# A change to a kernel

A Trainium2 kernel in Tile. Each change is traced through the code before it is run; then its result is given, and at the end why.

## The inputs

From the reference program:

~~~python
D_MODEL = 2048
BATCH = 1
SEQ = 256
DEPTH = 2
CHUNK = 64
Q_BLOCK = 128
N_MIXERS = 2
N_ATTN = (DEPTH + 1) // 2
N_RWKV = DEPTH // 2
DA_HEADS = 8
DA_HEAD_DIM = D_MODEL // DA_HEADS // 2
DA_V_DIM = 2 * DA_HEAD_DIM
ROT_DIM = DA_HEAD_DIM // 4
ROPE_THETA = 500000.0
DA_SUBLN_EPS = 1e-5
RW_HEAD = 64
RW_HEADS = D_MODEL // RW_HEAD
LORA_DECAY = 96
LORA_A = 96
LORA_GATE = 256
GN_EPS = 64e-5
FFN = 4 * D_MODEL
EPS = 1e-6
NEG_INF = -1e30
kernel_name = "hybrid_diffattn_rwkv7_sqrelu_stream"
_drawn_inputs = setup_inputs
def setup_inputs(seed: int = 0) -> dict:
    key = jax.random.key(seed)
    ks = iter(jax.random.split(key, 48))
    f32 = jnp.float32
    def nrm(shape, scale):
        return jax.random.normal(next(ks), shape, f32) * scale
    def gain(shape):
        return 1.0 + 0.02 * jax.random.normal(next(ks), shape, f32)
    D = D_MODEL
    sd = D ** -0.5
    return {
        "x": nrm((BATCH, SEQ, D), 1.0),
        "g_pre_mix": gain((DEPTH, D)),
        "g_post_mix": gain((DEPTH, D)),
        "g_pre_ffn": gain((DEPTH, D)),
        "g_post_ffn": gain((DEPTH, D)),
        "ffn_w1": nrm((DEPTH, D, FFN), sd),
        "ffn_w2": nrm((DEPTH, FFN, D), FFN ** -0.5),
        "da_wq": nrm((N_ATTN, D, 2 * DA_HEADS * DA_HEAD_DIM), sd),
        "da_wk": nrm((N_ATTN, D, 2 * DA_HEADS * DA_HEAD_DIM), sd),
        "da_wv": nrm((N_ATTN, D, DA_HEADS * DA_V_DIM), sd),
        "da_wo": nrm((N_ATTN, DA_HEADS * DA_V_DIM, D), sd),
        "da_lambda": nrm((N_ATTN, 4, DA_HEAD_DIM), 0.1),
        "da_subln": gain((N_ATTN, DA_V_DIM)),
        "rw_mix": jax.random.uniform(next(ks), (N_RWKV, 6, D), f32),
        "rw_wr": nrm((N_RWKV, D, D), sd),
        "rw_wk": nrm((N_RWKV, D, D), sd),
        "rw_wv": nrm((N_RWKV, D, D), sd),
        "rw_wo": nrm((N_RWKV, D, D), sd),
        "rw_w0": jax.random.uniform(next(ks), (N_RWKV, D), f32, -6.0, -1.0),
        "rw_w1": nrm((N_RWKV, D, LORA_DECAY), sd),
        "rw_w2": nrm((N_RWKV, LORA_DECAY, D), 0.1 * LORA_DECAY ** -0.5),
        "rw_a0": nrm((N_RWKV, D), 0.1),
        "rw_a1": nrm((N_RWKV, D, LORA_A), sd),
        "rw_a2": nrm((N_RWKV, LORA_A, D), 0.1 * LORA_A ** -0.5),
        "rw_g1": nrm((N_RWKV, D, LORA_GATE), sd),
        "rw_g2": nrm((N_RWKV, LORA_GATE, D), LORA_GATE ** -0.5),
        "rw_kk": 0.85 + 0.05 * jax.random.normal(next(ks), (N_RWKV, D), f32),
        "rw_ka": gain((N_RWKV, D)),
        "rw_rk": nrm((N_RWKV, RW_HEADS, RW_HEAD), 0.1),
        "rw_lnx_g": gain((N_RWKV, D)),
        "rw_lnx_b": nrm((N_RWKV, D), 0.01),
    }
def setup_inputs(seed=0):
    import zlib
    import numpy as np
    out = dict(_drawn_inputs(seed))
    spreads = {}
    factors = {'g_pre_ffn': 2.836,
     'g_post_ffn': 3.187,
     'da_subln': 8.956,
     'rw_w1': 8.0,
     'rw_w2': 8.0,
     'rw_lnx_g': 45.592,
     'rw_lnx_b': 64.0,
     'g_post_mix': 2.849,
     'rw_a0': 3.927,
     'rw_a1': 4.36,
     'rw_a2': 4.276,
     'rw_ka': 2.841,
     'rw_rk': 3.976}
    for name, (base, spread) in spreads.items():
        noise = np.random.default_rng([zlib.crc32(name.encode()), seed]).standard_normal(out[name].shape)
        drawn = base * np.exp(spread * noise) if base else spread * noise
        out[name] = __import__('jax').numpy.asarray(drawn.astype(out[name].dtype))
    for name, factor in factors.items():
        out[name] = (out[name] * factor).astype(out[name].dtype)
    return out
~~~

## The kernel

This version passes the check below. Parts that the changes do not touch are left out, as marked.

~~~python
import math
from contextlib import ExitStack, contextmanager
import numpy as np
import concourse.bass as bass
import concourse.tile as tile
from concourse import mybir
from concourse._compat import with_exitstack
F32 = mybir.dt.float32
F32R = mybir.dt.float32r
I32 = mybir.dt.int32
AF = mybir.ActivationFunctionType
ALU = mybir.AluOpType
AX = mybir.AxisListType
PSUM = bass.MemoryType.PSUM
D = 2048
S = 256
P = 128
KT = D // P
FFN = 4 * D
EPS = 1e-6
SUBLN_EPS = 1e-5
GN_EPS = 64e-5
HD = 128
ROT = 32
RAW = 4
DECAY_C = math.exp(-0.5)
VECS = ["gm0", "gm1", "gf0", "gf1", "mix0", "mix1", "mix2", "mix3", "mix4", "mix5", "w0", "a0", "kk", "ka", "rk", "lng", "lnb"]
class Kern:
    def __init__(self, ctx, tc, a, upto):
# ... lines 30 to 32 left out
        self.cp = ctx.enter_context(tc.tile_pool(name="const", bufs=1))
        self.wp = ctx.enter_context(tc.tile_pool(name="wts", bufs=1))
        self.sm = ctx.enter_context(tc.tile_pool(name="small", bufs=1))
        top = ctx.enter_context(tc.tile_pool(name="top", bufs=1, side="right"))
        self.top = top.tile([P, 120], F32, name="top")
        self.pp = None
        vec = self.cp.tile([P, len(VECS), KT], F32, name="vec")
        nc.scalar.dma_start(vec, a["vec"])
        self.vec = {n: vec[:, i, :] for i, n in enumerate(VECS)}
        self.ident = self.cp.tile([P, P], F32, name="ident")
        nc.gpsimd.dma_start(self.ident, a["c_id"])
        self.ones = self.cp.tile([P, P], F32, name="ones")
        nc.gpsimd.memset(self.ones, 1.0)
        V_ = self.vec
        half = self.cp.tile([P, 5, KT], F32, name="halfv")
# ... lines 48 to 58 left out
    def banks(self, ctx, name, **roles):
        self.pp = ctx.enter_context(self.tc.tile_pool(name=name, bufs=1, space=PSUM))
        self.roles = roles
    def ps(self, role):
        return self.pp.tile([P, 512], F32, name="ps_" + role, tag=role, bufs=self.roles[role])
    def shifted(self, pool, name, o=448):
        t = pool.tile([P, 1024 + 128], F32R, name=name)
        return t[:, o // 4:o // 4 + 1024].rearrange("p (k t) -> p k t", k=4)
    def small(self, n, name):
        return self.sm.tile([P, n], F32, name=name, tag="sm", bufs=48)
    def fetch(self, dram, eng=None):
        self.ahead.append(self._unit(dram, eng))
    def unit(self, dram):
        if not self.ahead:
            self.fetch(self.plan.pop(0) if self.plan else dram)
        u = self.ahead.pop(0)
        if self.plan and not self.hold:
            self.fetch(self.plan.pop(0))
        return u
    def _unit(self, dram, eng=None):
        out = []
        for src in self.raw(dram):
            out.append(self.pair())
            self.parts(*out[-1], src, slice(0, 1024), eng)
        return out
    def pair(self):
        return tuple(self.wp.tile([P, 1024], F32R, name="w" + y, tag="w" + y, bufs=4) for y in ("hi", "lo"))
    def parts(self, hi, lo, src, x, eng=None):
        self.nc.scalar.copy(hi[:, x], src[:, x])
        (eng or self.nc.vector).tensor_tensor(lo[:, x], src[:, x], hi[:, x].bitcast(F32), op=ALU.subtract)
    def raw(self, dram):
        out = []
        for x in range(0, dram.shape[-1], 1024):
            w = min(1024, dram.shape[-1] - x)
            raw = self.wp.tile([P, 1024], F32, name="raw", tag="raw", bufs=RAW)[:, :w]
            self.nc.sync.dma_start(raw, dram[:, x:x + w])
            out.append(raw)
        return out
# ... lines 97 to 117 left out
    def rms_scale(self, ss, n, width, eps, name, parts=1):
        if parts > 1:
            s1 = self.small(1, name + "_s")
            self.nc.vector.tensor_reduce(s1, ss, axis=AX.X, op=ALU.add)
            ss = s1
        v = self.small(n, name + "_v")
        self.nc.vector.tensor_scalar(v, ss, 1.0 / width, eps, op0=ALU.mult, op1=ALU.add)
        return self.rsqrt(v, n, name)
    def row(self, pool, dram, tag="row", bufs=1, width=D):
        r = pool.tile([P, width], F32, name=tag, tag=tag, bufs=bufs)
        self.nc.sync.dma_start(r, dram.partition_broadcast(P))
        return r
    def gains(self, pool, dram):
        def load(c, queue=self.nc.gpsimd):
            g = pool.tile([P, 512], F32, name="gpost", tag="gpost", bufs=2)
            queue.dma_start(g, dram[c * 512:c * 512 + 512].partition_broadcast(P))
            return g
        self.gain = {c: load(c, self.nc.sync) for c in range(2)}
        self.load_gain = load
    def beside(self, gen, delay=0):
        job = [delay, gen]
        if delay < 0:
            job[0] = next(gen)
        self.side.append(job)
        return job
    def tick(self):
        for job in list(self.side):
            job[0] -= 1
            if job[0] < 0:
                try:
                    job[0] += 1 + next(job[1])
                except StopIteration:
                    self.side.remove(job)
    def finish(self, *jobs):
        while any(j in self.side for j in jobs):
            self.tick()
    def wait(self, done):
        while not done():
            self.tick()
    def after(self, done):
        while not done():
            yield 0
    def mm_a(self, ps, XH, XL, unit, kt0, first, last, ts=range(2), x=slice(0, 512)):
        nc = self.nc
        for t in ts:
# ... lines 163 to 175 left out
    def mm_b(self, ps, XH, XL, unit, kt0, first, last):
        for m in range(2):
            for half in range(2):
                e = self.mm_bh(ps, XH, XL, unit[half], kt0 // 4 + half, m, first and half == 0, last and half == 1)
                self.tick()
        return e
    def kick(self):
        if not self.due:
            return []
        self.due = False
        with self.behind(self.done):
            return [self.nc.tensor.matmul(self.ps("d")[:, :8], lhsT=self.ident, rhs=self.ident[:, :8], start=True, stop=True)]
    def mm_bh(self, ps, XH, XL, half, c, m, first, last, ks=range(4)):
        nc = self.nc
        wh, wl = (w.rearrange("p (k c) -> p k c", k=4) for w in half)
        cl = slice(m * P, (m + 1) * P)
        for k in ks:
            xh, xl = XH[c][:, k, :], XL[c][:, k, :]
            with self.behind(*self.kick()):
                nc.tensor.matmul(ps[m], lhsT=wh[:, k, cl], rhs=xh, start=first and k == 0, stop=False)
            nc.tensor.matmul(ps[m], lhsT=wh[:, k, cl], rhs=xl, start=False, stop=False)
            e = nc.tensor.matmul(ps[m], lhsT=wl[:, k, cl], rhs=xh, start=False, stop=last and k == 3)
        return e
    def proj_b(self, w, XH, XL, evac, panels=range(8), roles=("mm",), kicks=()):
        for pn in panels:
            self.due = pn in kicks
            ps = [self.ps(roles[pn % len(roles)])[:, :S] for _ in range(2)]
            for u in range(2):
                self.done = self.mm_b(ps, XH, XL, self.unit(w[pn, u]), 8 * u, u == 0, u == 1)
            for m in range(2):
                evac(pn * 2 + m, ps[m])
    def open_x(self, ctx, name, side):
        self.xp = ctx.enter_context(self.tc.tile_pool(name=name, bufs=1, side=side))
        return [self.xp.tile([P, 2, 512], F32, name=f"{name}{c}") for c in range(4)]
    def open_acc(self, ctx, name):
        ap = ctx.enter_context(self.tc.tile_pool(name=name, bufs=1, side="right"))
        self.acc = [ap.tile([P, 2, 512], F32, name=f"{name}{c}") for c in range(4)]
    def square(self, src, ss, scale=1.0):
        junk = self.xp.tile([P, 512], F32, name="junk", tag="junk")[:, :src.shape[-1]]
        return self.nc.scalar.activation(junk, src, AF.Square, scale=scale, accum_out=ss)
    def rms(self, src, t):
        ss = self.small(4, "ss")
        for c in range(4):
            self.sqi = self.square(src[c][:, t, :], ss[:, c:c + 1])
        return self.rms_scale(ss, 1, D, EPS, "pre", 4)
    def spread(self, rs, tmp, role, bufs=1):
        nc = self.nc
        pb = self.ps(role)[:, :S]
        for t in range(2):
            nc.tensor.transpose(pb[:, t * P:(t + 1) * P], rs[t].to_broadcast([P, P]), self.ident)
        return pb
    def gained(self, hi, lo, src, g):
        return (self.nc.scalar.activation(hi, src, AF.Copy, scale=g),
                self.nc.vector.scalar_tensor_tensor(lo, src, g, hi.bitcast(F32), op0=ALU.mult, op1=ALU.subtract))
    @contextmanager
    def behind(self, *ins):
        with ExitStack() as ctx:
            for i in ins:
                ctx.enter_context(self.tc.issue_after(i.ins))
            yield
    def acc_add(self, c, ps, first):
        nc, acc = self.nc, self.acc[c]
        for t in range(2):
            if first:
                nc.scalar.copy(acc[:, t, :], ps[t])
            else:
                nc.vector.tensor_tensor(acc[:, t, :], ps[t], acc[:, t, :], op=ALU.add)
    def acc_last(self, c, ps, xs=None, tmp=None):
        for t in range(2):
            self.acc_tail(c, t, slice(0, 512), ps[t], xs, tmp)
    def acc_tail(self, c, t, x, ps, xs, tmp):
        nc, at = self.nc, self.acc[c][:, t, x]
# ... lines 248 to 263 left out
        if xs:
            junk = tmp.tile([P, 512], F32, name="junkv", tag="junkv", bufs=1)[:, x]
            e = nc.vector.scalar_tensor_tensor(junk, xt, 2.0 / D, at, op0=ALU.mult, op1=ALU.mult, accum_out=xa)
            self.tails[t] = e, self.square(at, aa, D ** -0.5)
    def rms_ahead(self, t):
        nc, r, n = self.nc, self.post[t], self.got[t]
        xx, xa, aa = (self.small(1, "mom1") for _ in range(3))
        for dst, src in zip((xx, xa, aa), self.mom[t]):
            nc.vector.tensor_reduce(dst, src[:, :n], axis=AX.X, op=ALU.add)
        nc.vector.tensor_scalar_add(xx, xx, EPS)
        v = self.small(1, "pre_v")
        nc.vector.tensor_scalar(v, aa, r, xa, op0=ALU.mult, op1=ALU.add)
        nc.vector.tensor_scalar(v, v, r, xx, op0=ALU.mult, op1=ALU.add)
        nc.vector.tensor_scalar_max(v, v, EPS)
        return self.rsqrt(v, 1, "pre")
    def postnorm(self, xs, after=None, ahead=False):
# ... lines 280 to 287 left out
        dg = []
        def part(ps, n, src, right, first, last):
            for t in range(2):
                for k in range(2):
                    x = slice((2 * (n % 2) + k) * P, (2 * (n % 2) + k + 1) * P)
                    nc.tensor.matmul(ps[:, k, t * P:(t + 1) * P], lhsT=src[n // 2][:, t, x], rhs=right[t],
                                     start=first and t + k == 0, stop=last and t + k == 2)
        def turn(n, role):
            ps = self.ps(role).rearrange("p (k t) -> p k t", k=2)
            part(ps, n, xs, [self.ident] * 2, True, False)
            def finish():
                if not dg:
                    for t in range(2):
                        dg.append(self.xp.tile([P, P], F32, name=f"dgp{t}"))
                        self.dgi = nc.vector.tensor_scalar_mul(dg[t], self.ident, rs[t])
                part(ps, n, acc, dg, False, True)
                return ps
            return finish
        def diagonals(t, room):
            both = self.small(1, "both")
            nc.vector.tensor_tensor(both, rs[t], self.next[t], op=ALU.mult)
            dg.append(self.xp.tile([P, P], F32, name=f"dgp{t}"))
            dg.append(room)
            for d, sc in zip(dg[-2:], (self.next[t], both)):
                self.dgi = nc.vector.tensor_scalar_mul(d, self.ident, sc)
        def scaled(ps, n, t):
            for k in range(2):
                x = slice((2 * (n % 2) + k) * P, (2 * (n % 2) + k + 1) * P)
                for y, src in enumerate((xs, acc)):
                    nc.tensor.matmul(ps[:, k, t * P:(t + 1) * P], lhsT=src[n // 2][:, t, x], rhs=dg[2 * t + y],
                                     start=t + k + y == 0, stop=t + k + y == 3)
        def turned(n, role):
            ps = self.ps(role).rearrange("p (k t) -> p k t", k=2)
            for t in range(2):
                for k in range(2):
                    x = slice((2 * (n % 2) + k) * P, (2 * (n % 2) + k + 1) * P)
                    nc.tensor.transpose(ps[:, k, t * P:(t + 1) * P], xs[n // 2][:, t, x], self.ident)
            return ps
        def update(c, t, aside=False):
            if aside:
                nc.scalar.activation(acc[c][:, t, :], acc[c][:, t, :], AF.Copy, scale=rs[t])
                return nc.gpsimd.tensor_tensor(xs[c][:, t, :], acc[c][:, t, :], xs[c][:, t, :], op=ALU.add)
            return nc.vector.scalar_tensor_tensor(xs[c][:, t, :], acc[c][:, t, :], rs[t], xs[c][:, t, :],
                                                  op0=ALU.mult, op1=ALU.add)
        return turn, turned, update, after, (diagonals, scaled)
    def attention(self, xs):
        nc, a, tc = self.nc, self.a, self.tc
        with ExitStack() as ctx:
            ac = ctx.enter_context(tc.tile_pool(name="at_c", bufs=1))
            vp = ctx.enter_context(tc.tile_pool(name="at_v", bufs=1))
            tmp = ctx.enter_context(tc.tile_pool(name="at_t", bufs=2))
            xhl = ctx.enter_context(tc.tile_pool(name="at_x", bufs=1))
            qkv = ctx.enter_context(tc.tile_pool(name="at_q", bufs=10))
            XH, XL = [], []
            xt = [vp.tile([P, 4, S], F32, name="xt", tag="v", bufs=4) for _ in range(4)]
# ... lines 343 to 345 left out
            for c in range(4):
                XH.append(self.shifted(xhl, f"xh{c}"))
                XL.append(self.shifted(xhl, f"xl{c}"))
                raw = self.wp.tile([P, 1024], F32, name="raw", tag="raw", bufs=RAW)
# ... lines 350 to 363 left out
            cst = ac.tile([P, 768], F32, name="cst")
            amask, rc, rsn = cst[:, 0:256], cst[:ROT, 256:512], cst[:ROT, 512:768]
            RB = ac.tile([P, S], F32, name="rb")
            rs, rq, due = [], [], []
            def scales():
                for t in range(2):
                    rs.append(self.rms(xs, t))
                    rq.append(self.small(1, "rq"))
                    nc.vector.tensor_scalar_mul(rq[t], rs[t], HD ** -0.5)
                nc.vector.tensor_copy(RB, self.spread(rs, tmp, "b"))
            def swapped(t):
                sw = tmp.tile([ROT, 4, S], F32, name="sw", tag="sw", bufs=1)
                nc.gpsimd.dma_start(sw[0:ROT // 2], t[ROT // 2:ROT])
                nc.gpsimd.dma_start(sw[ROT // 2:ROT], t[0:ROT // 2])
                return t, sw
            def rope(t, sw):
                bc = [ROT, 4, S]
                nc.vector.tensor_tensor(t[:ROT], t[:ROT], rc.unsqueeze(1).to_broadcast(bc), op=ALU.mult)
                nc.vector.tensor_tensor(sw, sw, rsn.unsqueeze(1).to_broadcast(bc), op=ALU.mult)
                nc.vector.tensor_tensor(t[:ROT], t[:ROT], sw, op=ALU.add)
            QK = [[qkv.tile([P, 4, S], F32, name=f"{n}{c}", tag="qk") for n in "qk"] for c in range(4)]
            Q, K = ([x[i] for x in QK] for i in range(2))
            def ev_q(m, ps):
                nc.scalar.copy(Q[m // 4][:, m % 4, :], ps)
                if m == 1:
                    nc.sync.dma_start(cst, a["c_at"])
                if m % 4 == 3:
                    due.append(swapped(Q[m // 4]))
                    nc.sync.dma_start(xs[m // 4], xv[m // 4])
                if m % 4 == 1 and due:
                    rope(*due.pop())
            def ev_k(m, ps):
                if not rs:
                    scales()
                e = nc.vector.tensor_tensor(K[m // 4][:, m % 4, :], ps, RB, op=ALU.mult)
                if m % 4 == 1:
                    with tc.issue_after(e.ins):
                        rope(*due.pop())
                if m % 4 == 3:
                    due.append(swapped(K[m // 4]))
# ... lines 404 to 409 left out
            pr = ac.tile([P, 2, 128], F32, name="pr")
# ... lines 411 to 420 left out
            V, OH, OL = [], [], []
            for c in range(4):
# ... lines 423 to 425 left out
                v = vp.tile([P, 2, 512], F32, name="v", tag="v", bufs=4)
# ... lines 427 to 431 left out
                OH.append(qkv.tile([P, 4, S], F32R, name="oh", tag="qk"))
                OL.append(qkv.tile([P, 4, S], F32R, name="ol", tag="qk"))
# ... lines 434 to 436 left out
            self.gains(ctx.enter_context(tc.tile_pool(name="at_g", bufs=1, side="right")), a["gpost"][0])
# ... lines 438 to 446 left out
    def attn_pair(self, j, qb, Q, K, V, OH, OL, amask, rq, nlam, gsub, tmp):
# ... lines 448 to 454 left out
        s = tmp.tile([P, 2, S], F32, name="s", tag="s")[:, :, :ke]
# ... lines 456 to 466 left out
        pd = tmp.tile([P, S], F32, name="pd", tag="pd")[:, :ke]
# ... lines 468 to 473 left out
        pdT = tmp.tile([P, S], F32, name="pdT", tag="pdT")[:, :ke]
# ... lines 475 to 481 left out
        junk = tmp.tile([P, 256], F32, name="junk2", tag="pd2")
# ... lines 483 to 485 left out
        on = tmp.tile([P, 256], F32, name="on", tag="on")
        nc.vector.scalar_tensor_tensor(on, po, rs, gsub, op0=ALU.mult, op1=ALU.mult)
# ... lines 488 to 492 left out
        dst = (slice(None), slice(b0, b0 + 2), slice(qb * P, (qb + 1) * P))
# ... lines 494 to 496 left out
    def ffn(self, i, xs, fin, store=None):
        nc, a, tc = self.nc, self.a, self.tc
        w1, w2 = a["ffn1"][i], a["ffn2"][i]
        with ExitStack() as ctx:
            pool = ctx.enter_context(tc.tile_pool(name=f"ff{i}", bufs=8))
            tmp = ctx.enter_context(tc.tile_pool(name=f"ff{i}_t", bufs=2))
            xhl = ctx.enter_context(tc.tile_pool(name=f"ff{i}_x", bufs=1))
            XH, XL = ([self.shifted(xhl, f"fx{y}{c}") for c in range(4)] for y in "hl")
# ... lines 505 to 534 left out
            RB = xhl.tile([P, S], F32, name="frb")
# ... lines 536 to 541 left out
            for fb in range(4):
                UH, UL = [], []
                def evac(m, ps):
                    m = m % 16
                    if m % 4 == 0:
                        UH.append(pool.tile([P, 4, S], F32R, name="uh", tag="pan"))
                        UL.append(pool.tile([P, 4, S], F32R, name="ul", tag="pan"))
                    r = tmp.tile([P, S], F32, name="r", tag="r", bufs=3)
                    nc.vector.scalar_tensor_tensor(r, ps, 0.0, RB, op0=ALU.max, op1=ALU.mult)
                    nc.vector.tensor_tensor(r, r, r, op=ALU.mult)
                    nc.scalar.copy(UH[-1][:, m % 4, :], r)
                    nc.vector.tensor_tensor(UL[-1][:, m % 4, :], r, UH[-1][:, m % 4, :].bitcast(F32), op=ALU.subtract)
# ... lines 554 to 558 left out
                if fb == 3:
                    self.gains(ctx.enter_context(tc.tile_pool(name=f"ff{i}_g", bufs=1, side="right")), a["gpostf"][i])
# ... lines 561 to 590 left out
    def rwkv(self, xs, fin, xctx, pctx):
        nc, a, tc = self.nc, self.a, self.tc
        outer = ExitStack()
        pool = outer.enter_context(tc.tile_pool(name="rw", bufs=1))
        self.tri = pool.tile([P, P], F32, name="tri")
        nc.gpsimd.dma_start(self.tri, a["c_rw"][:, 0:P])
        V_ = self.vec
        self.HG = tuple(pool.tile([P, 2, S], F32R, name=f"hg{y}") for y in "hl")
        self.PL = [pool.tile([P, 4, 4], F32, name=f"PL{g}") for g in range(4)]
        self.bon = [pool.tile([P, 2, 8], F32, name=f"bon{g}") for g in range(4)]
        dr = outer.enter_context(tc.tile_pool(name="rwd", bufs=1, space=bass.MemoryType.DRAM))
        xd = [dr.tile([P, 2, 512], F32, name=f"xd{c}") for c in range(4)]
        self.kbd = [dr.tile([P, 4, 4, 64], F32, name=f"kbd{c}") for c in range(8)]
        self.ard = [dr.tile([P, 8, 2, 64], F32, name=f"ard{c}") for c in range(8)]
        self.md = [dr.tile([P, 32, 32], F32, name=f"md{i}") for i in range(2)]
        self.ttd = [dr.tile([P, 32, 32], F32, name=f"ttd{i}") for i in range(2)]
        self.tnd = [dr.tile([64, 32, 32], F32, name=f"tnd{i}") for i in range(2)]
        def split(hi, lo, src, eng=nc.vector):
            nc.scalar.copy(hi, src)
            eng.tensor_tensor(lo, src, hi.bitcast(F32), op=ALU.subtract)
        kctx, vctx, mctx = ExitStack(), ExitStack(), ExitStack()
        with ExitStack() as kc:
            rp = kc.enter_context(tc.tile_pool(name="rr", bufs=1))
            cst = rp.tile([P, 880], F32, name="rcst")
# ... lines 615 to 618 left out
            self.HW, self.HA = (tuple(rp.tile([P, 1, S], F32R, name=f"h{x}{y}") for y in "hl") for x in "wa")
            R = [rp.tile([P, 4, S], F32, name=f"r{c}") for c in range(4)]
            mix = kc.enter_context(tc.tile_pool(name="rmix", bufs=8))
            with ExitStack() as ctx:
                lt = ctx.enter_context(tc.tile_pool(name="rp_l", bufs=2))
                xp = ctx.enter_context(tc.tile_pool(name="rp_x", bufs=1))
                pj = ctx.enter_context(tc.tile_pool(name="rp", bufs=1))
                XX = [xp.tile([P, 4, S], F32, name=f"xx{c}") for c in range(4)]
                HN = [pj.tile([P, 4, S + 1], F32, name=f"hnT{c}") for c in range(4)]
                tmp = ctx.enter_context(tc.tile_pool(name="rp_t", bufs=6))
# ... lines 629 to 631 left out
                def ev_r(m, ps):
                    nc.scalar.copy(R[m // 4][:, m % 4, :], ps)
                def mixed(i, c):
                    m = tmp.tile([P, 4, S], F32, name="m", tag="m")
                    for k in range(4):
                        nc.vector.scalar_tensor_tensor(m[:, k, :], XX[c][:, k, :], V_[f"mix{i}"][:, 4 * c + k:4 * c + k + 1],
                                                       HN[c][:, k, 1:], op0=ALU.mult, op1=ALU.add)
                    return m
                def pair(mp, tag):
                    return tuple([mp.tile([P, 4, S], F32R, name=f"m{y}", tag=tag, bufs=8) for _ in range(4)] for y in "hl")
                def mixed_split(i, mp, tag, eng=nc.vector):
                    MH, ML = pair(mp, tag)
                    for c in range(4):
                        split(MH[c], ML[c], mixed(i, c), eng)
                    return MH, ML
                def lora(i, w, n, hid):
                    M = [mixed(i, c) for c in range(4)]
# ... lines 649 to 656 left out
                    for m in range(n):
                        t = lt.tile([P, S], F32, name="t", tag="t")
# ... lines 659 to 664 left out
                MH, ML = pair(mix, "mix")
# ... lines 666 to 669 left out
                def half(pn, c, *ins):
                    hl = self.pair()
                    with self.behind(*ins):
                        self.parts(*hl, raws[pn][c % 2], slice(0, 1024))
                    un[pn, c] = hl
                half(0, 0)
                dgr = lt.tile([P, S], F32, name="dgr", tag="t")
# ... lines 677 to 679 left out
                def bank(n):
                    tiles.append(self.ps(roles[n]).rearrange("p (k t) -> p k t", k=2))
# ... lines 682 to 688 left out
                def ev_h(n):
                    for k in range(2):
                        kt = 2 * n + k
                        nc.scalar.activation(HN[n // 2][:, kt % 4, 1:], tiles[n][:, k, :], AF.Copy, scale=gm[:, kt:kt + 1])
                ev_h(0)
                for c in range(4):
                    m = tmp.tile([P, 4, S], F32, name="m", tag="m")
# ... lines 696 to 749 left out
                xvp = vctx.enter_context(tc.tile_pool(name="rxv", bufs=1, side="right"))
# ... lines 751 to 753 left out
                VH, VL = mixed_split(3, xvp, "xv")
# ... lines 755 to 759 left out
                MH, ML = mixed_split(2, mix, "mix")
            inv = vctx.enter_context(tc.tile_pool(name="rinv", bufs=1, side="right"))
            tmp = kc.enter_context(tc.tile_pool(name="rk_t", bufs=1))
            kcur = [None]
            def ev_k(m, ps):
                g, q = m // 4, (m // 2) % 2
                if m % 2 == 0:
                    kcur[0] = tmp.tile([P, 2, S], F32, name="kr", tag="kr")
                nc.scalar.copy(kcur[0][:, m % 2, :], ps)
                if m % 2 == 1:
                    ops.append(self.beside(self.scan_operands(g, q, tmp, R[g][:, 2 * q:2 * q + 2, :], kcur[0]), -1))
            v0 = inv.tile([P, 2, 512], F32, name="v0")
            ops, done = [], set()
            def inverses():
                for part in range(2):
                    yield from self.after(lambda: len(ops) >= 4 * part + 4 and not any(o in self.side for o in ops[:4 * part + 4]))
                    yield 3
                    yield from self.inverse_blocks(part, inv)
                    done.add(("inv", part))
            un = [[] for _ in range(8)]
            def load(pn):
                l2 = self.raw(a["l2"][pn // 2, 0][:, 512 * (pn % 2):512 * (pn % 2) + 512])[0]
                un[pn] += [tmp.tile([P, 512], F32R, name=f"l2{y}", tag=f"l2{y}") for y in "hl"]
                split(un[pn][0], un[pn][1], l2)
                yield 0
# ... lines 785 to 796 left out
            def vpanel(c):
                ps = [self.ps("a") for _ in range(2)]
                for g in range(4):
                    self.mm_a(ps, VH, VL, self.unit(a["rwv"][g, c]), 4 * g, g == 0, g == 3)
                def evac(v):
                    for t in range(2):
                        nc.scalar.copy(v[:, t, :], ps[t])
                    V.append(v)
                    done.add(("v", c))
                return evac
            V = []
# ... lines 808 to 810 left out
        ld = outer.enter_context(tc.tile_pool(name="rs_l", bufs=1))
        sp = outer.enter_context(tc.tile_pool(name="rs", bufs=1))
        self.mid = None
        pre, OH, OL = {}, {}, {}
        G = {}
        def pres():
            for g in range(4):
                yield from self.after(lambda: g < 1 or ("kbt", g - 1) in done)
                yield from self.after(lambda: g < 2 or ("chain", g - 2) in done)
                pre[g] = yield from self.scan_pre(g, ld, sp)
                done.add(("pre", g))
        def emit(g, t, o):
            if g not in OH:
                OH[g] = self.mid.tile([P, 4, S], F32R, name="roh", tag="oT", bufs=6)
                OL[g] = self.mid.tile([P, 4, S], F32R, name="rol", tag="oT", bufs=6)
            split(OH[g][:, :, t * P:(t + 1) * P], OL[g][:, :, t * P:(t + 1) * P], o)
            live.remove((g, t))
            done.add(("out", g, t))
# ... lines 829 to 831 left out
                def gate():
                    yield from self.after(lambda: g == 0 or ("norm", g - 1, 1) in done)
                    yield from self.gate(g, sp, G[g])
                    done.add(("gate", g))
# ... lines 836 to 844 left out
        def chains():
            for g in range(4):
                yield from self.after(lambda: ("pre", g) in done and ("v", g) in done and ("inv", g // 2) in done)
                yield from self.scan_chain(g, sp, pre[g], V[g], lambda *x: self.beside(norm(*x)), done)
                done.add(("chain", g))
# ... lines 850 to 853 left out
        for c in range(1, 4):
            vpanel(c)(sp.tile([P, 2, 512], F32, name="v", tag="v", bufs=3))
        self.wait(lambda: ("inv", 1) in done and ("norm", 0, 1) in done)
        vctx.close()
        self.mid = mid = mctx.enter_context(tc.tile_pool(name="rm", bufs=1, side="right"))
        self.acc = [mid.tile([P, 2, 512], F32, name=f"racc{c}") for c in range(4)]
        for h in held:
            emit(*h)
        def wo(g):
            self.wait(lambda: ("out", g, 0) in done and ("out", g, 1) in done)
            for c in range(4):
                ps = [self.ps("a" if g < 2 or c % 2 else "mm") for _ in range(2)]
                X = [{g: x[g]} for x in (OH, OL)]
                self.mm_a(ps, *X, self.unit(a["rwo"][g, c]), 4 * g, True, True)
                if g < 3:
                    self.acc_add(c, ps, g == 0)
                else:
                    self.acc_last(c, ps)
            done.add(("wo", g))
# ... lines 873 to 881 left out
        def after():
            mctx.close()
            self.acc = None
        return xs, lambda: self.postnorm(xs, after)
    def decays(self, g, q, tmp, rq, un):
        nc, V_ = self.nc, self.vec
        self.op = {}
        def T2(name, bufs=1):
            self.op[name] = tmp.tile([P, 2, S], F32, name=name, tag=name, bufs=bufs)
            return self.op[name]
# ... lines 892 to 913 left out
        ar = self.op["ar"] = tmp.tile([P, 8, 2, 64], F32, name="ar", tag="AR", bufs=2)
        nc.vector.tensor_tensor(ar[:, :, 1, :], rq.rearrange("p i (c t) -> p (i c) t", t=64),
                                Pc.rearrange("p i (c t) -> p (i c) t", t=64), op=ALU.mult)
        k1 = T2("k1", 1)
        for i in range(2):
            kt = 4 * g + 2 * q + i
            nc.vector.tensor_scalar(k1[:, i, :], tha[:, i, :], V_["kah"][:, kt:kt + 1], V_["kac"][:, kt:kt + 1],
                                    op0=ALU.mult, op1=ALU.add)
    def scan_operands(self, g, q, tmp, rq, kq):
        nc, V_ = self.nc, self.vec
        def T2(name, bufs=1):
            return tmp.tile([P, 2, S], F32, name=name, tag=name, bufs=bufs)
        tha, Pc, iP, k1, ar = (self.op[n] for n in ("tha", "Pc", "iP", "k1", "ar"))
        kk0 = T2("kk0", 2)
        for i in range(2):
            kt = 4 * g + 2 * q + i
            nc.scalar.activation(kk0[:, i, :], kq[:, i, :], AF.Copy, scale=V_["kk"][:, kt:kt + 1])
        nc.vector.tensor_tensor(k1, k1, kq, op=ALU.mult)
        sq = T2("cs")
        nc.scalar.activation(sq, kk0, AF.Square)
        kb = tmp.tile([P, 4, 4, 64], F32, name="kb", tag="KB", bufs=2)
        def c4(x):
            return x.rearrange("p i (b c t) -> p (i b) c t", b=2, c=2)
        def c8(x):
            return x.rearrange("p i (c t) -> p (i c) t", t=64)
        rk = T2("rk")
        for i in range(2):
            kt = 4 * g + 2 * q + i
# ... lines 942 to 947 left out
        pb = pst[:, 8:16].rearrange("p (t h) -> p t h", t=2)
        for src, dst in ((sq, pn), (rk, pb)):
            for t in range(2):
                for i in range(2):
                    nc.tensor.matmul(dst[:, t, :], lhsT=src[:, i, t * P:(t + 1) * P], rhs=self.ind[:, i, :],
                                     start=i == 0, stop=i == 1)
        nc.scalar.copy(self.bon[g][:, :, 4 * q:4 * q + 4], pb)
        n2 = self.small(8, "n2")
        nc.vector.tensor_scalar_max(n2, pst[:, 0:8], 1e-24)
        rnx = tmp.tile([P, 512], F32, name="rnx", tag="rnx")
# ... lines 958 to 975 left out
        for i in range(2):
            for c in range(4):
                for e in range(2):
                    x = slice(64 * e, 64 * e + 64)
                    nc.tensor.matmul(ps[x, i, c, :], lhsT=kb[x, 2 * i + c // 2, 1 + c % 2, :], rhs=ar[x, 4 * i + c, 0, :],
                                     start=True, stop=True)
        ms = tmp.tile([P, 8, 64], F32, name="ms", tag="ms")
        nc.scalar.copy(ms, ps.rearrange("p i c t -> p (i c) t"))
        for e in range(2):
            for blk in range(2):
                p0 = 64 * e + 32 * blk
                row = 64 * blk + (2 * (g % 2) + q) * 16 + e * 8
                nc.gpsimd.dma_start(self.md[g // 2][row:row + 8].rearrange("r s t -> s r t"),
                                    ms[p0:p0 + 32, :, 32 * blk:32 * blk + 32])
    def inverse_blocks(self, part, sp):
        nc = self.nc
        eng, queue = [(nc.vector, nc.scalar), (nc.gpsimd, nc.gpsimd)][part]
        MT = sp.tile([P, 32, 32], F32, name="MT", tag="MT")
        queue.dma_start(MT, self.md[part])
        TN = sp.tile([P, 32, 32], F32, name="TN", tag="TN")
# ... lines 996 to 998 left out
        for j in range(31):
            n, w = 31 - j, j + 1
            pd = sp.tile([P, 256], F32, name="pd", tag="pd", bufs=1)
# ... lines 1002 to 1006 left out
        TT = sp.tile([P, 32, 32], F32, name="TT", tag="MT")
        (nc.gpsimd.tensor_copy if part else nc.scalar.copy)(TT, TN.rearrange("p i s -> p s i"))
        queue.dma_start(self.ttd[part], TT)
        queue.dma_start(self.tnd[part], TN[:64])
    @staticmethod
    def hx(h):
        return (h // 4) * 4 + (h % 2) * 2 + (h % 4) // 2
    def scan_pre(self, g, ld, sp):
        nc = self.nc
        KB, AR = [], []
        for q in range(2):
            kb = ld.tile([P, 4, 4, 64], F32, name="kb2", tag="KB", bufs=2)
            ar = ld.tile([P, 8, 2, 64], F32, name="ar2", tag="AR", bufs=4)
            (nc.scalar if g else nc.sync).dma_start(kb, self.kbd[2 * g + q])
            (nc.scalar if g else nc.sync).dma_start(ar, self.ard[2 * g + q])
            KB.append(kb.rearrange("p (i b) (e x) t -> p i (b e) (x t)", i=2, e=2))
            AR.append(ar.rearrange("p (i c) s t -> p i c s t", i=2))
# ... lines 1024 to 1027 left out
        QT = []
        for pr_ in range(4):
            q, i = pr_ // 2, pr_ % 2
            ps = [self.ps(r).rearrange("p (c x) -> p c x", c=4) for r in "dc"]
            for c in range(4):
                for e in range(2):
                    x = slice(64 * e, 64 * e + 64)
                    nc.tensor.matmul(ps[e][:, c, :], lhsT=KB[q][x, i, c, :],
                                     rhs=AR[q][x, i, c].rearrange("p s t -> p (s t)"), start=True, stop=True)
            for e in range(2):
                qt = sp.tile([P, 4, 128], F32, name="qt", tag="QT", bufs=16)
                nc.vector.tensor_tensor(qt, ps[e], self.tri.unsqueeze(1).to_broadcast([P, 4, 128]), op=ALU.mult)
                QT.append(qt)
            yield 1 if g else 0
        for q in range(2):
            x = KB[q].rearrange("p i c x -> p (i c) x")
            pl = self.PL[g][:, 2 * q:2 * q + 2, :].rearrange("p i c -> p (i c)")
            (nc.gpsimd if g > 1 else nc.vector).tensor_tensor(x, x, pl.unsqueeze(2).to_broadcast([P, 8, 128]), op=ALU.mult)
        yield 0
        return KB, AR, QT
    def scan_chain(self, g, sp, pre, v, norm, done):
        nc, a = self.nc, self.a
        KB, AR, QT = pre
        aside = nc.gpsimd if g else nc.vector
        def bB(c):
            return 64 * (1 - c % 2)
        def bK(c):
            return 64 * (c % 2)
        TP = sp.tile([P, 8, 2, 64], F32, name="TP", tag="TP")
        T1 = sp.tile([P, 8, 2, 32], F32, name="T1", tag="W")
        VU = sp.tile([P, 4, 512], F32, name="VU", tag="VU")
        for par in range(2):
            b = 64 * (1 - par)
            r0 = (g % 2) * 32 + par
            nc.scalar.dma_start(T1[b:b + 32].rearrange("s h a i -> s (h a) i"),
                                self.tnd[g // 2][r0:r0 + 31:2].rearrange("r s i -> s r i"))
            for blk in (1, 0):
                dst = TP[b + 32 * blk:b + 32 * blk + 32].rearrange("s h a i -> s (h a) i")[:, :, 32 * blk:32 * blk + 32]
                nc.scalar.dma_start(dst, self.ttd[g // 2][64 * blk + r0:64 * blk + r0 + 31:2].rearrange("r s i -> s r i"))
            nc.gpsimd.memset(TP[b + 32:b + 64, :, :, 0:32], 0.0)
        for c in range(4):
            nc.scalar.copy(VU[bK(c):bK(c) + 64, c, :], v[bK(c):bK(c) + 64, c // 2, :])
        yield 0
        KBT = []
        for pr_ in range(4):
# ... lines 1073 to 1075 left out
            kt_ = sp.tile([P, 3, 128], F32, name="kbt", tag="KBT", bufs=4)
            nc.scalar.copy(kt_.rearrange("p c x -> p (c x)"), ps[:, :3 * P])
            KBT.append(kt_)
            if pr_ % 2:
                yield 0
        done.add(("kbt", g))
        hx = self.hx
        ps1 = self.ps("mm").rearrange("p (h a i) -> p h a i", h=8, a=2)
        for h in range(8):
            for ap_ in range(2):
                for par, b in ((0, 64), (1, 0)):
                    nc.tensor.matmul(ps1[b + 32:b + 64, hx(h), ap_, :], lhsT=QT[h][b:b + 32, 2 * ap_ + par, 32:64],
                                     rhs=T1[b:b + 32, hx(h), ap_, :], start=True, stop=True)
        for b in (64, 0):
            nc.scalar.copy(T1[b + 32:b + 64], ps1[b + 32:b + 64])
        yield 0
        ps2 = self.ps("mm").rearrange("p (h a i) -> p h a i", h=8, a=2)
        for h in range(8):
            for ap_ in range(2):
                for b in (64, 0):
                    nc.tensor.matmul(ps2[b:b + 32, h, ap_, :], lhsT=T1[b + 32:b + 64, h, ap_, :],
                                     rhs=TP[b + 32:b + 64, h, ap_, 32:64], start=True, stop=True)
        for b in (64, 0):
            nc.scalar.copy(TP[b:b + 32, :, :, 32:64], ps2[b:b + 32])
        W = sp.tile([P, 512], F32, name="W", tag="W")
        SB = sp.tile([P, 4, 128], F32, name="SB", tag="SB")
        SD = sp.tile([P, 4, 64], F32, name="SD", tag="SD")
        nc.gpsimd.memset(SB, 0.0)
        wps, yps = None, None
        def within(c0):
            ps = self.ps("mm")
            for h in range(8):
                for c in (c0, c0 + 1):
                    x = slice(h * 64, (h + 1) * 64)
                    nc.tensor.matmul(ps[bB(c):bB(c) + 64, x], lhsT=QT[h][bK(c):bK(c) + 64, c, 0:64],
                                     rhs=VU[bK(c):bK(c) + 64, c, x], start=h == 0, stop=c == 0 and h == 7)
            return ps
        wps = within(0)
        for c in range(4):
            t, b, tb = c // 2, bB(c), 64 * (c % 2)
            if c % 2 == 0:
                yps = self.ps("b")
            if c:
                for pr_ in range(4):
                    for s, dst in ((0, wps[b:b + 64, :]), (1, yps[tb:tb + 64, :])):
                        nc.tensor.matmul(dst[:, pr_ * P:(pr_ + 1) * P], lhsT=AR[pr_ // 2][:, pr_ % 2, c, s, :],
                                         rhs=SB[:, pr_, :], start=s == 1 and pr_ == 0, stop=s == 0 and pr_ == 3)
            nc.scalar.copy(W[b:b + 64, :], wps[b:b + 64, :])
            if 0 < c < 3:
                for e in range(2):
                    x = slice(64 * e, 64 * e + 64)
                    aside.tensor_tensor(SD[x], SB[x, :, x], self.PL[g][x, :, c].unsqueeze(2).to_broadcast([64, 4, 64]),
                                        op=ALU.mult)
            yield 0
            pu = self.ps("mm")
            for h in range(8):
                nc.tensor.matmul(pu[b:b + 64, h * 64:(h + 1) * 64], lhsT=TP[b:b + 64, hx(h), t, :],
                                 rhs=W[b:b + 64, h * 64:(h + 1) * 64], start=True, stop=True)
            nc.scalar.copy(VU[b:b + 64, c, :], pu[b:b + 64, :])
            if c < 3:
                ps = self.ps("mm")[:, :256].rearrange("p (r x) -> p r x", r=4)
            if c == 1:
                wps = within(2)
            yield 0
            if c < 3:
                for pr_ in range(4):
                    for e in range(2):
                        x = slice(64 * e, 64 * e + 64)
                        nc.tensor.matmul(ps[x, pr_, :], lhsT=KBT[pr_][:, c, x],
                                         rhs=VU[:, c, (2 * pr_ + e) * 64:(2 * pr_ + e + 1) * 64], start=True, stop=True)
                for e in range(2):
                    x = slice(64 * e, 64 * e + 64)
                    if c:
                        nc.vector.tensor_tensor(SB[x, :, x], ps[x], SD[x], op=ALU.add)
                    else:
                        nc.vector.tensor_copy(SB[x, :, x], ps[x])
            if c % 2:
                for h in range(8):
                    for d in (c - 1, c):
                        db = 64 * (d % 2)
                        nc.tensor.matmul(yps[db:db + 64, h * 64:(h + 1) * 64], lhsT=QT[h][:, d, 64:128],
                                         rhs=VU[:, d, h * 64:(h + 1) * 64], start=d == 0 and h == 0, stop=h == 7)
                norm(g, t, yps, v)
            yield 0
    def gate(self, g, sp, G):
        nc = self.nc
        self.hold = True
        yield from self.after(lambda: not self.ahead)
        hi, lo = (x.rearrange("p (i c) -> p i c", i=2) for x in self._unit(self.a["l2"][g, 1])[0])
        G.append(sp.tile([P, 4, S], F32, name="G", tag="G"))
        yield 0
        for q in range(2):
            pg = self.ps("d").rearrange("p (i t) -> p i t", i=2)
            for i in range(2):
                c = slice((2 * q + i) * P, (2 * q + i + 1) * P)
                for k in range(2):
                    nc.tensor.matmul(pg[:, i, :], lhsT=hi[:, k, c], rhs=self.HG[0][:, k, :], start=k == 0, stop=False)
                    nc.tensor.matmul(pg[:, i, :], lhsT=hi[:, k, c], rhs=self.HG[1][:, k, :], start=False, stop=False)
                    nc.tensor.matmul(pg[:, i, :], lhsT=lo[:, k, c], rhs=self.HG[0][:, k, :], start=False, stop=k == 1)
            nc.scalar.copy(G[0][:, 2 * q:2 * q + 2, :], pg)
            yield 0
        self.hold = False
    def group_norm(self, g, t, sp, yps, v, G, room, live):
        nc = self.nc
# ... lines 1180 to 1184 left out
        YN = sp.tile([P, 512], F32, name="YN", tag="YN")
        BV = sp.tile([P, 512], F32, name="BV", tag="BV")
# ... lines 1187 to 1199 left out
        o = sp.tile([P, 4, P], F32, name="o", tag="o", bufs=3)
# ... lines 1201 to 1216 left out
def tile_kernel(ctx, tc, a, out, upto=4):
# ... lines 1218 to 1221 left out
    kn.open_acc(xctx, "acc1")
    kn.banks(pctx, "ps1", mm=3, a=2, b=1, c=1, d=1)
    fin = kn.attention(xs)
    if upto >= 2:
# ... lines 1226 to 1229 left out
    def store(t):
        rs = kn.rms_scale(kn.pss[t][:, :kn.got[t]], 1, D, EPS, "post", 4)
        for c in (3, 0, 1, 2):
            acc, x = kn.acc[c][:, t, :], xs[c][:, t, :]
            if c >= 2 + t:
                nc.scalar.activation(acc, acc, AF.Copy, scale=rs)
                nc.gpsimd.tensor_tensor(x, acc, x, op=ALU.add)
            else:
                nc.vector.scalar_tensor_tensor(x, acc, rs, x, op0=ALU.mult, op1=ALU.add)
        for c in (0, 1, 2, 3):
            nc.sync.dma_start(o[c][:, t, :], xs[c][:, t, :])
    if upto >= 4:
        kn.ffn(1, xs, fin, store)
        after = None
    else:
        _, _, update, after, _ = fin()
        for t in range(2):
# ... lines 1247 to 1253 left out
def _units_a(w):
    k, n = w.shape
    return np.ascontiguousarray(w.reshape(k // 512, 4, P, n // 512, 512).transpose(0, 3, 2, 1, 4)).reshape(
        k // 512, n // 512, P, 2048)
def _units_b(w):
    k, n = w.shape
    return np.ascontiguousarray(w.reshape(k // 1024, 8, P, n // 256, 256).transpose(3, 0, 2, 1, 4)).reshape(
        n // 256, k // 1024, P, 2048)
def _pad(w, rows, cols):
    out = np.zeros((rows, cols), w.dtype)
    out[:w.shape[0], :w.shape[1]] = w
    return out
# ... lines 1266 to 1271 left out
    at = np.zeros((P, 768), f)
# ... lines 1273 to 1285 left out
    return np.eye(P, dtype=f), at, rw
def _layout(x, g_pre_mix, g_post_mix, g_pre_ffn, g_post_ffn, ffn_w1, ffn_w2, da_wq, da_wk, da_wv, da_wo,
            da_lambda, da_subln, rw_mix, rw_wr, rw_wk, rw_wv, rw_wo, rw_w0, rw_w1, rw_w2, rw_a0, rw_a1, rw_a2,
            rw_g1, rw_g2, rw_kk, rw_ka, rw_rk, rw_lnx_g, rw_lnx_b):
    A = {}
# ... lines 1291 to 1311 left out
def build(A, upto=4):
    import concourse.bacc as bacc
    nc = bacc.Bacc("TRN2", target_bir_lowering=False, num_devices=1)
    aps = {k: nc.dram_tensor(f"in_{k}", v.shape, mybir.dt.from_np(v.dtype), kind="ExternalInput").ap()
           for k, v in A.items()}
    out = nc.dram_tensor("out_0", (S, D), F32, kind="ExternalOutput").ap()
    with tile.TileContext(nc) as tc:
        tile_kernel(tc, aps, out, upto)
    return nc, {f"in_{k}": v for k, v in A.items()}
def kernel(**inputs):
    from concourse.bass_utils import run_bass_kernel_spmd
    nc, arrays = build(_layout(**{k: np.asarray(v) for k, v in inputs.items()}))
    r = run_bass_kernel_spmd(nc, [arrays], core_ids=[0])
    return r.results[0]["out_0"].reshape(1, S, D)
~~~

## The check

Each version is built for the chip and then run in the instruction-level simulator with its race detector on. The run must end, and the outputs must be finite and agree with the reference within bounds. A version can fail by a data race, a semaphore race, a deadlock, NaN or inf, wrong values, a read of memory that it has not written, or a refusal by the build. The simulator fills memory that was never written with NaN and refuses most reads of bytes that still belong to an earlier tile. Tile gives a tile its slot at its first write; tiles of one tag take their slots in the order in which the code first writes them, while other ready work may be reordered; a deadlock over slots is found when the kernel is built. The race detector takes semaphore waits and drains, with what follows from them, as order. Queue order serves between TensorE's matmuls and transposes, except in the row-tile case below; on another engine it does not order a compute instruction's write after an earlier compute instruction's read, whatever the distance. It also counts as data races, when nothing orders them, two engines on one PSUM bank and 32-partition quadrant, reads included; two matmuls from different row tiles of one tiling mode into one bank and quadrant; and two Pool instructions in which different Q7 cores both read or both write the same 16 partitions, the cores being counted from each operand's start partition. A wait on an engine's compute instruction covers its earlier compute instructions. Most reads of SBUF or PSUM bytes last written under another tensor's name are refused, padding included.

## Change 1, to the kernel above

~~~diff
--- before.py
+++ after.py
@@ -1062,8 +1062,13 @@
             nc.scalar.dma_start(T1[b:b + 32].rearrange("s h a i -> s (h a) i"),
                                 self.tnd[g // 2][r0:r0 + 31:2].rearrange("r s i -> s r i"))
             for blk in (1, 0):
-                dst = TP[b + 32 * blk:b + 32 * blk + 32].rearrange("s h a i -> s (h a) i")[:, :, 32 * blk:32 * blk + 32]
-                nc.scalar.dma_start(dst, self.ttd[g // 2][64 * blk + r0:64 * blk + r0 + 31:2].rearrange("r s i -> s r i"))
+                for e in range(2):
+                    b1 = (64 - b if e else b) + 32 * blk
+                    for q in range(2):
+                        dst = TP[b1:b1 + 32, 4 * q + 2 * e:4 * q + 2 * e + 2].rearrange("s h a i -> s (h a) i")
+                        r1 = 64 * blk + r0 + 16 * q + 8 * e
+                        nc.scalar.dma_start(dst[:, :, 32 * blk:32 * blk + 32],
+                                            self.ttd[g // 2][r1:r1 + 7:2].rearrange("r s i -> s r i"))
             nc.gpsimd.memset(TP[b + 32:b + 64, :, :, 0:32], 0.0)
         for c in range(4):
             nc.scalar.copy(VU[bK(c):bK(c) + 64, c, :], v[bK(c):bK(c) + 64, c // 2, :])
@@ -1084,7 +1089,8 @@
         for h in range(8):
             for ap_ in range(2):
                 for par, b in ((0, 64), (1, 0)):
-                    nc.tensor.matmul(ps1[b + 32:b + 64, hx(h), ap_, :], lhsT=QT[h][b:b + 32, 2 * ap_ + par, 32:64],
+                    b1 = (64 - b if h % 2 else b) + 32
+                    nc.tensor.matmul(ps1[b1:b1 + 32, hx(h), ap_, :], lhsT=QT[h][b:b + 32, 2 * ap_ + par, 32:64],
                                      rhs=T1[b:b + 32, hx(h), ap_, :], start=True, stop=True)
         for b in (64, 0):
             nc.scalar.copy(T1[b + 32:b + 64], ps1[b + 32:b + 64])
@@ -1102,6 +1108,13 @@
         SD = sp.tile([P, 4, 64], F32, name="SD", tag="SD")
         nc.gpsimd.memset(SB, 0.0)
         wps, yps = None, None
+        def swap(dst, src, b, back=False):
+            for e in range(2):
+                bs, bd = b, 64 - b if e else b
+                if back:
+                    bs, bd = bd, bs
+                x, y = (z.rearrange("p (h e x) -> p h e x", e=2, x=64) for z in (dst, src))
+                nc.scalar.copy(x[bd:bd + 64, :, e, :], y[bs:bs + 64, :, e, :])
         def within(c0):
             ps = self.ps("mm")
             for h in range(8):
@@ -1120,7 +1133,7 @@
                     for s, dst in ((0, wps[b:b + 64, :]), (1, yps[tb:tb + 64, :])):
                         nc.tensor.matmul(dst[:, pr_ * P:(pr_ + 1) * P], lhsT=AR[pr_ // 2][:, pr_ % 2, c, s, :],
                                          rhs=SB[:, pr_, :], start=s == 1 and pr_ == 0, stop=s == 0 and pr_ == 3)
-            nc.scalar.copy(W[b:b + 64, :], wps[b:b + 64, :])
+            swap(W, wps, b)
             if 0 < c < 3:
                 for e in range(2):
                     x = slice(64 * e, 64 * e + 64)
@@ -1129,9 +1142,10 @@
             yield 0
             pu = self.ps("mm")
             for h in range(8):
-                nc.tensor.matmul(pu[b:b + 64, h * 64:(h + 1) * 64], lhsT=TP[b:b + 64, hx(h), t, :],
-                                 rhs=W[b:b + 64, h * 64:(h + 1) * 64], start=True, stop=True)
-            nc.scalar.copy(VU[b:b + 64, c, :], pu[b:b + 64, :])
+                b1 = 64 - b if h % 2 else b
+                nc.tensor.matmul(pu[b1:b1 + 64, h * 64:(h + 1) * 64], lhsT=TP[b1:b1 + 64, hx(h), t, :],
+                                 rhs=W[b1:b1 + 64, h * 64:(h + 1) * 64], start=True, stop=True)
+            swap(VU[:, c, :], pu, b, True)
             if c < 3:
                 ps = self.ps("mm")[:, :256].rearrange("p (r x) -> p r x", r=4)
             if c == 1:
~~~

### Trace

1. The hunks, all in `scan_chain`.
- Hunk 1: each `TP` load from `ttd` is split into four DMAs over `e`, `q`. Slots `4q+2e..4q+2e+1` go to partition base `(64-b if e else b)+32*blk`.
- Hunk 2: the `ps1` (tag `mm`) output moves to `b1 = (64-b if h%2 else b)+32`; operands stay at `b:b+32`.
- Hunk 3: new helper `swap`, two ScalarE copies, the second shifted by 64 partitions.
- Hunk 4: `W` is filled from `wps` by `swap`.
- Hunk 5: the `pu` matmuls use `b1` for output, `TP` and `W`; `VU[:, c, :]` is filled by `swap(..., True)`.

2. Slot mapping. `hx(h)` for h=0..7 gives 0,2,1,3,4,6,5,7, so odd h lands in slots 2,3,6,7, which are `4q+2e` and `4q+2e+1` with e=1. In the old load, row `r0+2j` went to j = 2·slot+a, a row offset of 4·slot+2a. For slot `4q+2e+s` that is 16q+8e+4s+2a. The new slice `r1:r1+7:2` has offsets 0,2,4,6, four rows, matching `(h a)` of size 2×2. The largest row is 64+33+24+6 = 127, inside the 128 rows of `ttd`. The sources are unchanged; only odd heads change half.

3. Is all of `TP` written? For par=0 (b=64), e=0 slots go to 64..127 and e=1 slots to 0..63; par=1 is the mirror. Diagonal blocks are covered for all slots in both halves. The `memset` of `TP[b+32:b+64,:,:,0:32]` covers both halves and is disjoint from the DMA columns 32:64 on those partitions. `TP[b:b+32,:,:,32:64]` comes from `ps2`. No unwritten read.

4. Values through `ps1` and `ps2`. For odd h, par=0, the result goes to 32:64 and `TP` block 1 for par=0 odd slots is also at 32:64. The copies move `ps1[96:128]` and `ps1[32:64]`, where each slot is written once: even heads with par 0 or odd heads with par 1 at 96, the reverse at 32. The `ps2` loop treats all slots and both b alike, so its result lands at `b:b+32` in the swapped half, beside block 0 of the same parity. This is consistent.

5. Values through `pu`. For c=0, b=64, t=0: `swap(W, wps, 64)` copies even heads 64→64 and odd heads 64→0. Column h·64 = (h//2)·128 + (h%2)·64 matches `(h e x)`. For odd h, `TP[0:64, hx(h), 0]` holds par=0, which is c%2. The back swap has e=1: bs=0, bd=64, so it reads `pu[0:64]` odd columns into `VU[64:128]`. Only written parts of `W` and `pu` are read. For c=1 and c=3, b=0 and the mirror holds. `VU[bK(c)]` is untouched. Arithmetic agrees with the old version.

6. Legality of the shifted copies. They are `nc.scalar.copy` of 64 partitions, PSUM to SBUF, starts 0 and 64, fp32, partitions from dim 0. The Trainium skill does not say whether an ACT input and output may start at different partitions; this stays open as a small build risk. Both copies of one swap are on ScalarE and write disjoint bytes, so the two copies do not conflict with each other.

7. Row tiles in `ps1`. The Trainium skill, page "TensorE: Matmul & The Clock Gate", says the row tile follows the operands' start partition and the column tile follows the output's. `ps1` is one `[P,512]` tile: 8·2·32 = 512 fp32, one bank. In the passing code the row tile at 64 always writes quadrant 3 (96:128) and the row tile at 0 always writes quadrant 1 (32:64), so a quadrant sees one row tile only. The new trips:
- h=0, par=0: rows 64:96, output 96:128.
- h=0, par=1: rows 0:32, output 32:64.
- h=1, par=0: b=64, b1=32, rows 64:96, output 32:64.
- h=1, par=1: b=0, b1=96, rows 0:32, output 96:128.
- h=7 repeats h=1; h=4 repeats h=0.
Quadrant 1 is therefore written by h=0, ap_=1, par=1 from row tile 0, and by the very next matmul, h=1, ap_=0, par=0, from row tile 64. Both are K=32, M=32, the same tiling mode.

8. Does anything order these two? There is no `yield`, no `behind` and no other engine's instruction inside the loop. The columns differ (`hx(0)`=0, `hx(1)`=2), so there is no byte dependency, and Tile gives two TensorE instructions on one tile queue order only. A wait for `QT[1]` is a wait on VectorE; that `qt` was made in `scan_pre`, before these matmuls, so it does not follow from the h=0 matmul. The Trainium skill, page "PSUM — Partial Sum Buffer", states that different row tiles may not use one bank at the same time, and that such writes into one bank and quadrant raise a collision. The check counts this case as a data race and excludes it from queue order. The race is present on every schedule, first at g=0.

9. The `pu` loop, same question. For c=0, even h use rows 64:128 and write partitions 64:128; odd h use rows 0:64 and write 0:64. Row tile and quadrants move together, so each quadrant sees one row tile. `ps2` is unchanged in pattern: rows 96→quadrant 2, rows 32→quadrant 0. Neither conflicts.

10. Reuse of `W` across c. At c=1, `swap` writes `W[0:64]` even columns and `W[64:128]` odd columns, bytes not read at c=0; at c=2 it overwrites bytes read at c=0 by TensorE, a cross-engine write-after-read on one tile that Tile tracks with a semaphore. `W` shares tag `W` with `T1`, and its first write still follows the `ps2` matmuls, so the slot order is as before. The added DMAs on the scalar queue write disjoint parts of `TP`, and no tile grows. The lines building `KBT` and the body of `inverse_blocks` are left out and are not relied on.

11. Weighing. Data layout, coverage and slots close. The shifted ScalarE copy is a possible build refusal with nothing printed to establish it. The cross-row-tile writes into quadrants 1 and 3 of the `ps1` bank are certain and come in the first `scan_chain` call. The forecast is a data race reported as a PSUM bank conflict between consecutive `ps1` matmuls.

Verdict before the run: it fails with a data race (chance of passing: 6 in 100).

### Result

The version failed with a data race.

~~~text
PsumBankConflict: PSUM bank conflict (core 0): PE WRITE(ps_mm_15380) and the earlier PE WRITE(ps_mm_15380) both use PSUM bank 0, partitions 32-63, and nothing orders them: the earlier instruction is PE instruction #9348 and engine PE is only synchronized with PE instructions through #9328. PSUM collision: two Tensor Engine matmuls from different row tiles (stationary operands at SBUF partitions 0 and 64, tiling mode 32x32) write the same PSUM bank quadrant (partitions 32-63 and 32-63) without ordering. The PE array runs different row tiles of one tiling mode concurrently; on trn2 this is NRT error 1004 (PSUM_COLLISION) at 4 or more fp32 columns per matmul and silently wrong sums at 1-2 columns.
Prior Instruction I-15384 :  PE Matmult out=[dt.float32@ps_mm_15380_set+16416:[[512, 32], [1, 32]]] in=[dt.float32@T1_15286_set+32:[[512, 32], [1, 32]], dt.float32@qt_15187_set+416:[[512, 32], [1, 32]]] start_tensor_calc=True stop_tensor_calc=True tile_size=(32, 32) tile_position=(0, 32) 
Current Instruction I-15385 :  PE Matmult out=[dt.float32@ps_mm_15380_set+16512:[[512, 32], [1, 32]]] in=[dt.float32@T1_15286_set+32896:[[512, 32], [1, 32]], dt.float32@qt_15189_set+32800:[[512, 32], [1, 32]]] start_tensor_calc=True stop_tensor_calc=True tile_size=(32, 32) tile_position=(64, 32) 
~~~

## Trying a fix

Steps 7 and 8 hold this fault: I-15384 is h=0, ap_=1, par=1 at offset 16416, I-15385 is h=1, ap_=0, par=0 at 16512. Row tiles 0 and 64 meet in partitions 32-63. The output's b1 is the slip; the copy into T1 can move odd heads.

~~~diff
--- before.py
+++ after.py
@@ -1090,9 +1090,11 @@
             for ap_ in range(2):
                 for par, b in ((0, 64), (1, 0)):
-                    b1 = (64 - b if h % 2 else b) + 32
-                    nc.tensor.matmul(ps1[b1:b1 + 32, hx(h), ap_, :], lhsT=QT[h][b:b + 32, 2 * ap_ + par, 32:64],
+                    nc.tensor.matmul(ps1[b + 32:b + 64, hx(h), ap_, :], lhsT=QT[h][b:b + 32, 2 * ap_ + par, 32:64],
                                      rhs=T1[b:b + 32, hx(h), ap_, :], start=True, stop=True)
         for b in (64, 0):
-            nc.scalar.copy(T1[b + 32:b + 64], ps1[b + 32:b + 64])
+            for e in range(2):
+                b1 = (64 - b if e else b) + 32
+                x, y = (z.rearrange("p (q e s) a i -> p q e (s a i)", q=2, e=2) for z in (T1, ps1))
+                nc.scalar.copy(x[b1:b1 + 32, :, e, :], y[b + 32:b + 64, :, e, :])
         yield 0
         ps2 = self.ps("mm").rearrange("p (h a i) -> p h a i", h=8, a=2)
~~~

Row tile 64 now writes only quadrant 3 of ps1 and row tile 0 only quadrant 1. Four ScalarE copies fill the same T1 bytes, with slots 2, 3, 6 and 7 changing half as TP does, so ps2 finds matching operands. No bank or SBUF space is added. The risk is the partition-shifted copies, though swap already passed the build with such shifts, and a later fault in swap or the TP loads that the collision hid. Chance of passing: 88 in 100.

The patched version passed the check.

The pass confirms the mapping of odd heads to the other half, through `T1`, `TP`, `W` and `pu`, in the simulator; the patched version was not run on a chip. The patch cures the fault: in `ps1` each quadrant again has one row tile, and no wait is added between the matmuls. It gives up the shifted output of hunk 2, for four ScalarE copies in place of two. The other hunks stay, and no other printed place needs mending.

## Why change 1 failed

The rule comes from the check and the Trainium skill, "PSUM — Partial Sum Buffer": matmuls from different row tiles of one tiling mode must not write one bank and quadrant without ordering. Before the change, `ps1[b + 32:b + 64]` tied each quadrant to one row tile.

A chip would be harmed: the skill page records error 1004 at 4 or more columns, and these matmuls write 32 (not run).

The trace in hindsight. Steps 7 and 8 decided it, and they hold: they named the pair of matmuls that the message reports.

Step 6's doubt about a refusal is settled for the build: the failing version was built and run as far as the conflict, and the patched version keeps `swap`. The pass also supports steps 5 and 9, in the simulator. Step 4's shifted `ps1` output was not run to the end; the patched version puts the same values into `T1` by another way. No second fault showed.

To carry over. When a change moves the output partitions of small-K matmuls without moving their operands, list for each PSUM bank and quadrant the operand start partitions that write it. Two row tiles of one tiling mode that write one bank and quadrant need a wait or an explicit drain, or outputs in separate quadrants (as in the patch) or banks, even at disjoint columns.
